# A change to a kernel

A Trainium2 kernel in Tile. Each change is traced through the code before it is run; then its result is given, and at the end why.

## The inputs

From the reference program:

~~~python
D_MODEL = 1024
BATCH = 1
SEQ = 256
DEPTH = 4
CTX_LEN = 256
GRID_W = 64
N_MIXERS = 3
N_SGU_LAYERS = (DEPTH + 2) // 3
N_RWKV_LAYERS = (DEPTH + 1) // 3
N_MLA_LAYERS = DEPTH // 3
RMS_EPS = 1e-6
SGU_WIDTH = 2 * D_MODEL
SGU_CHUNK = 128
SGU_GROUPS = 8
SGU_GROUP_W = SGU_WIDTH // SGU_GROUPS
RWKV_HEAD = 64
RWKV_WIDTH = D_MODEL
RWKV_HEADS = RWKV_WIDTH // RWKV_HEAD
RWKV_DECAY_LORA = 64
RWKV_ICLR_LORA = 64
RWKV_LN_EPS = 64e-5
RWKV_N_LERP = 6
MLA_HEADS = 16
MLA_NOPE = 128
MLA_ROPE = 64
MLA_QK_DIM = MLA_NOPE + MLA_ROPE
MLA_VDIM = 128
MLA_Q_RANK = 768
MLA_KV_RANK = 256
MLA_WIDTH = MLA_HEADS * MLA_VDIM
MLA_QBLOCK = 128
MLA_SCALE = MLA_QK_DIM ** -0.5
ROPE_BASE = 10000.0
ROPE_FREQS_PER_AXIS = MLA_ROPE // 4
kernel_name = 'hybrid_sgu_rwkv7_mla_dit_trunk'
~~~

The reference program's inputs, by name, type and shape:

~~~text
x: float32 [1, 256, 1024]
c: float32 [1, 1024]
ctx: float32 [1, 256, 1024]
c_ctx: float32 [1024]
ada_w: float32 [4, 1024, 3072]
ada_b: float32 [4, 3072]
sgu_w_in: float32 [2, 1024, 6144]
sgu_gain: float32 [2, 2048]
sgu_w_s: float32 [2, 8, 128, 128]
sgu_b_s: float32 [2, 8, 128]
sgu_w_out: float32 [2, 2048, 1024]
rwkv_mu: float32 [1, 6, 1024]
rwkv_w_in: float32 [1, 4, 1024, 1024]
rwkv_w_lora1: float32 [1, 2, 1024, 64]
rwkv_w_lora2: float32 [1, 2, 64, 1024]
rwkv_w0: float32 [1, 2, 1024]
rwkv_a_lora1: float32 [1, 2, 1024, 64]
rwkv_a_lora2: float32 [1, 2, 64, 1024]
rwkv_a0: float32 [1, 2, 1024]
rwkv_k_k: float32 [1, 1024]
rwkv_k_a: float32 [1, 1024]
rwkv_r_k: float32 [1, 16, 64]
rwkv_ln_gain: float32 [1, 1024]
rwkv_ln_bias: float32 [1, 1024]
rwkv_w_out: float32 [1, 1024, 1024]
mla_w_in: float32 [1, 1024, 3136]
mla_q_norm: float32 [1, 768]
mla_kv_norm: float32 [1, 256]
mla_w_uq: float32 [1, 768, 3072]
mla_w_ukv: float32 [1, 256, 4096]
mla_qk_gain_q: float32 [1, 192]
mla_qk_gain_k: float32 [1, 192]
mla_w_out: float32 [1, 2048, 1024]
~~~

## The kernel

This version passes the check below. Parts that the changes do not touch are left out, as marked.

~~~python
from contextlib import ExitStack
import numpy as np
import concourse.bass as bass
import concourse.tile as tile
from concourse import mybir
F32 = mybir.dt.float32
F32R = mybir.dt.float32r
AF = mybir.ActivationFunctionType
ALU = mybir.AluOpType
AX = mybir.AxisListType
PSUM = bass.MemoryType.PSUM
D = 1024
KD = 8
T = 512
# ... lines 15 to 24 left out
def layout(inp):
# ... lines 26 to 43 left out
    for c, nm in enumerate("rkvz"):
        o["rw_" + nm] = fm_tiles(a["rwkv_w_in"][0, c], 8, 2)
    o["rw_o"] = fm_tiles(a["rwkv_w_out"][0], 8, 2)
    for nm in "wa":
# ... lines 48 to 54 left out
    o["masks"] = np.tile(np.concatenate([strict, incl], 1), (2, 1))
# ... lines 56 to 83 left out
def body(tc, I, out, upto=4, dbg=None):
    nc = tc.nc
    ctx = ExitStack()
    const = ctx.enter_context(tc.tile_pool(name="const", bufs=1))
    V, S, PE = nc.vector, nc.scalar, nc.tensor
    def ps(name, tag=None):
        tag = tag or env["ps"][0][0]
        return env["pp"].tile([128, 512], F32, tag=tag, name=name, bufs=dict(env["ps"])[tag])
    def pool(stack, name, **kw):
        return stack.enter_context(tc.tile_pool(name=name, bufs=1, reuse_waits="tile", **kw))
    def act_set(name):
        tc.keep_in_program_order(S.preload_act_table_set(name))
    def interleave(*flows):
        flows = [iter(f) for f in flows]
        while flows:
            for f in list(flows):
                if next(f, flows) is flows:
                    flows.remove(f)
    env = {}
    def at(name, dtype=F32, shape=(128, 512)):
        if shape[1] <= 256 and env["nb"]:
            return env["a"].tile(list(shape), dtype, tag="b", name=name, bufs=env["nb"])
        return env["a"].tile(list(shape), dtype, tag="a", name=name, bufs=env["na"])
# ... lines 107 to 128 left out
    ident = load("ident", I["ident"], [128, 128])
# ... lines 130 to 135 left out
    def wload(src, n=2048):
# ... lines 137 to 147 left out
    S.activation(th, cond, AF.Tanh, scale=0.5)
    V.scalar_tensor_tensor(out=th, in0=th, scalar=1.0, in1=cond, op0=ALU.add, op1=ALU.mult)
    V.tensor_scalar(scp[:, :, 0:2], th, 0.5, None, ALU.mult)
    mods = [const.tile([128, 24, 2], F32, name=f"mod{i}") for i in range(4)]
    def ada_first(chunks):
        pt = ps("adaT")
        for n in chunks:
# ... lines 155 to 159 left out
            pm = ps("adap")
# ... lines 161 to 203 left out
    def sq_add(k, t0):
# ... lines 205 to 207 left out
        else:
            sq = accp.tile([128, T], F32, tag="sq", name="sq", bufs=2)
# ... lines 210 to 213 left out
    def rsqrt_bc(dst, src, scale, bias):
        S.activation(dst, src, AF.Ln, scale=scale, bias=bias)
        S.activation(dst, dst, AF.Exp, scale=-0.5)
# ... lines 217 to 222 left out
    def norm_mod(m, t0, hs):
        r = norm_rstd(t0)
        for k in range(KD):
# ... lines 226 to 229 left out
            split(h[:, t0:T], hs[k][:, :, t0:T])
    def pair(name, n=T):
        return env["a"].tile([128, 2, n], F32R, tag="p" if n == T else "a", name=name, bufs=env["npair"] if n == T else env["na"])
    def split(src, x):
        S.copy(x[:, 0], src)
        V.tensor_tensor(x[:, 1], src, x[:, 0], ALU.subtract)
# ... lines 236 to 243 left out
    def both(p, n, name="pb"):
        t = at(name, shape=(128, n))
        S.copy(t, p[:, 0:n])
        if n == 256:
            V.tensor_tensor(t, t, p[:, 256:512], ALU.add)
        return t
    def out_proj(src, sT, m, t0, sq=True, done=None):
        for o in range(KD):
            p = ps("op")
            if o % 2 == 0:
                hi, lo = wload(src[o // 2])
            for k in range(8):
                sl = slice((k * 2 + o % 2) * 128, (k * 2 + o % 2 + 1) * 128)
                mm3(p, hi[:, sl], lo[:, sl], sT[k], k == 0, k == 7)
            if t0:
                for c in range(2):
                    V.scalar_tensor_tensor(out=xT[:, o, t0:T], in0=p[:, c * 256:c * 256 + 256], scalar=m[:, 16 + o, 1:2],
                                           in1=xT[:, o, t0:T], op0=ALU.mult, op1=ALU.add)
            else:
                for c, a, b in segs(t0):
                    V.scalar_tensor_tensor(out=xT[:, o, a:b], in0=p[:, a:b], scalar=m[:, 16 + o, c:c + 1],
                                           in1=xT[:, o, a:b], op0=ALU.mult, op1=ALU.add)
            if sq:
# ... lines 267 to 269 left out
    def sgu(j, m, t0, done=None, mid=None):
        n = T - t0
        tbs = list(range(t0 // 128, 4))
        hs = [pair("hp") for _ in range(KD)]
        gain = load(f"sgu_gain{j}", I[f"sgu_gain{j}"], [128, 16])
        ws = env["a"].tile([128, 8, 128], F32, tag="ws", name="ws")
        nc.sync.dma_start(out=ws, in_=I[f"sgu_ws{j}"])
        bs = env["a"].tile([128, 8, 128], F32, tag="bs", name="bs")
        nc.sync.dma_start(out=bs, in_=I[f"sgu_bs{j}"])
# ... lines 279 to 282 left out
        norm_mod(m, t0, hs)
        ss = const.tile([128, 4, 4], F32, tag="ss", name="ss")
        v = {}
        for c in range(4):
            pv = {tb: ps("pv") for tb in tbs}
            for half in range(2):
                whi, wlo = wload(I[f"sgu_v{j}"][c * 2 + half])
                for kk in range(4):
                    k = half * 4 + kk
                    for tb in tbs:
                        sl = slice(tb * 128, tb * 128 + 128)
                        ws_ = slice(kk * 512, kk * 512 + 512)
                        PE.matmul(pv[tb], hs[k][:, 0, sl], whi[:, ws_], start=k == 0, stop=False)
                        PE.matmul(pv[tb], hs[k][:, 0, sl], wlo[:, ws_], start=False, stop=False)
                        PE.matmul(pv[tb], hs[k][:, 1, sl], whi[:, ws_], start=False, stop=k == 7)
            for tb in tbs:
                if tb % 2 == 0:
                    v2 = env["a"].tile([128, 2, T], F32, tag="p", name="v", bufs=env["npair"])
                v[c, tb] = v2[:, tb % 2, :]
                S.activation(v[c, tb], pv[tb], AF.Gelu_apprx_tanh)
                sq = at("vsq")
                S.activation(sq, v[c, tb], AF.Square, accum_out=ss[:, tb, c:c + 1])
# ... lines 305 to 307 left out
        V.tensor_reduce(out=rs[:, t0 // 128:], in_=ss[:, t0 // 128:, :], op=ALU.add, axis=AX.X)
        rsqrt_bc(rs[:, t0 // 128:], rs[:, t0 // 128:], 1.0 / 2048, eps)
# ... lines 310 to 314 left out
        for g in range(8):
            pu, pz = [], []
            for nm, dst in (("u", pu), ("z", pz)):
                whi, wlo = wload(I[f"sgu_{nm}{j}"][g])
                for b in range(2):
                    p = ps("p" + nm)
                    for k in range(KD):
                        sl = slice(k * 256 + b * 128, k * 256 + b * 128 + 128)
                        mm3(p, whi[:, sl], wlo[:, sl], hs[k][:, :, t0:T], k == 0, k == 7)
                    dst.append(both(p, 256, nm) if n == 256 else p)
            for b in range(2):
                pm = ps("pm")
                for i, tb in enumerate(tbs):
                    d0 = g * 256 + b * 128
                    PE.matmul(pm[:, i * 128:(i + 1) * 128], v[d0 // 512, tb][:, d0 % 512:d0 % 512 + 128], ws[:, g, :],
                              start=True, stop=True)
                q = g * 2 + b
                tz, gu, mx = at("tz", shape=(128, n)), at("gu", shape=(128, n)), at("mx", shape=(128, n))
                S.activation(tz, pz[b], AF.Tanh, scale=0.5)
                V.scalar_tensor_tensor(out=tz, in0=tz, scalar=1.0, in1=pz[b], op0=ALU.add, op1=ALU.mult)
                S.activation(gu, pu[b], AF.Gelu_apprx_tanh)
                V.tensor_tensor(gu, gu, tz, ALU.mult)
                V.scalar_tensor_tensor(out=mx.rearrange("p (c q) -> p c q", c=nb),
                                       in0=pm[:, 0:n].rearrange("p (c q) -> p c q", c=nb), scalar=gh[:, q:q + 1],
                                       in1=bh[:, g, None, :].to_broadcast([128, nb, 128]), op0=ALU.mult, op1=ALU.add)
# ... lines 340 to 342 left out
                sT.append(s)
            if g % 4 == 3:
                last = g == 7
                out_proj(I[f"sgu_o{j}"][4 * (g // 4):4 * (g // 4) + 4], sT, m, t0, sq=last and j == 0, done=done if last else None)
                sT = []
    KAPPA2 = 0.5 * float(np.exp(-0.5))
    def rwkv(m):
        vec = load("rw_vec", I["rw_vec"], [128, 15, 8])
        masks = load("masks", I["masks"], [128, 128])
        bd = load("bd", I["bd"], [128, 128])
        bdm = const.tile([128, 128], F32, name="bdm")
        V.tensor_scalar(bdm, bd, 1.0 / 64, None, ALU.mult)
        half = const.tile([128, 5, 8], F32, name="half")
        V.tensor_scalar(half[:, 0:4, :], vec[:, 6:10, :], 0.5, None, ALU.mult)
        V.tensor_scalar(half[:, 4, :], vec[:, 11, :], 0.5, None, ALU.mult)
        kab = const.tile([128, 8], F32, name="kab")
        V.tensor_scalar(kab, half[:, 4, :], -1.0, 1.0, ALU.mult, ALU.add)
        eps12 = const.tile([128, 1], F32, name="eps12")
        nc.gpsimd.memset(eps12, 1e-12)
        epsln = const.tile([128, 1], F32, name="epsln")
        nc.gpsimd.memset(epsln, 64e-5)
        lstack = ExitStack()
        lp = pool(lstack, "rkv", side="right")
        wl = lp.tile([128, T], F32, name="wl")
        al = lp.tile([128, T], F32, name="al")
        dp = lstack.enter_context(tc.tile_pool(name="dram", bufs=1, space=bass.MemoryType.DRAM))
        spill = {}
        hstack = ExitStack()
        with phase("1", 5, 16):
            hx = pool(hstack, "hx", side="right")
            hp, xx = [], []
            rstd = norm_rstd(0)
            for k in range(KD):
                p = hx.tile([128, 2, 258], F32, tag="hp", name="hp", bufs=8)
                nc.gpsimd.memset(p[:, :, 0:258:257], 0.0)
                t = at("t")
                V.tensor_tensor(t, xT[:, k, :], rstd, ALU.mult)
                for c in range(2):
                    S.activation(p[:, c, 1:257], t[:, c * 256:(c + 1) * 256], AF.Identity, scale=m[:, 8 + k, c:c + 1], bias=m[:, k, c:c + 1])
                x = hx.tile([128, 2, 256], F32, tag="xx", name="xx", bufs=8)
                V.tensor_tensor(x, p[:, :, 0:256], p[:, :, 2:258], ALU.add)
                V.scalar_tensor_tensor(out=x, in0=x, scalar=0.5, in1=p[:, :, 1:257], op0=ALU.mult, op1=ALU.subtract)
                hp.append(p)
                xx.append(x)
            def lerp(c):
                res = []
                for k in range(KD):
                    t = at("xs")
                    V.scalar_tensor_tensor(out=t.rearrange("p (c t) -> p c t", c=2), in0=xx[k], scalar=vec[:, c, k:k + 1],
                                           in1=hp[k][:, :, 1:257], op0=ALU.mult, op1=ALU.add)
                    x = pair("xs")
                    split(t, x)
                    res.append(x)
                return res
            def proj(src, ob, n, xs, evac):
                for o in range(n):
                    if o % ob == 0:
                        hi, lo = wload(src[o // ob], 1024 * ob)
                    p = ps("pj")
                    for k in range(KD):
                        sl = slice((k * ob + o % ob) * 128, (k * ob + o % ob + 1) * 128)
                        mm3(p, hi[:, sl], lo[:, sl], xs[k], k == 0, k == KD - 1)
                    evac(o, p)
            proj(I["rw_w1"], 1, 1, lerp(4), lambda o, p: S.activation(wl, p, AF.Tanh))
            proj(I["rw_a1"], 1, 1, lerp(5), lambda o, p: S.copy(al, p))
            def keep(nm):
                def f(o, p):
                    t = hx.tile([128, T], F32, tag="ev", name="ev", bufs=4)
                    if nm == "z":
                        S.activation(t, p, AF.Tanh, scale=0.5)
# ... lines 413 to 428 stand in the diff
        cmask = st("cmask", [128, 8, 64], 1)
        nc.gpsimd.memset(cmask, 1.0)
        nc.gpsimd.memset(cmask[:, :, 0:1], 0.0)
# ... lines 432 to 577 stand in the diff
            for s in range(1, 31):
                n = 31 - s
                tv = tmp[:, 0:n * s].rearrange("p (t j) -> p t j", t=n)
# ... lines 581 to 607 stand in the diff
                        q = 64 * h
                        PE.matmul(px[q:q + 32, uu * 32:uu * 32 + 32], GT[q + 32:q + 64, u, :], X[q + 32:q + 64, u, 32:64],
                                  start=True, stop=True, tile_position=(q + 32, q))
# ... lines 611 to 678 stand in the diff
                S.activation(y, y, AF.Identity, scale=vec[:, 13, o:o + 1], bias=vec[:, 14, o:o + 1])
                V.tensor_tensor(y, y, f["bonus"][pr], ALU.add)
# ... lines 681 to 695 stand in the diff
                t = at("s")
                nc.sync.dma_start(out=t, in_=spill["s", o])
                sT[o] = pair("s")
                split(t, sT[o])
            out_proj(I["rw_o"], sT, m, 0)
        lstack.close()
    def mla(m):
        with phase("2", 0, 0, 2, psum=(("pA", 4), ("pB", 4))):
            ep = env["a"]
            def tl(tag, shape, bufs, dtype=F32):
                return ep.tile(list(shape), dtype, tag=tag, name=tag, bufs=bufs)
            q256 = [128, 256]
            vec = tl("vec", [128, 12], 1)
            nc.sync.dma_start(out=vec, in_=I["ml_vec"])
            rope = tl("rope", [128, 2, 256], 1)
            nc.sync.dma_start(out=rope, in_=I["rope"])
            swap = tl("swap", [128, 128], 1)
            nc.sync.dma_start(out=swap, in_=I["swap"])
            lsc = tl("lsc", [128, 1], 1)
            nc.gpsimd.memset(lsc, float(-0.5 * np.log(192.0)))
            X = slice(256, 512)
            hs = [[None] * KD for c in range(2)]
            r = norm_rstd(0, tl("lt", [128, T], 3))
            act_set("exp_and_others")
            for k in range(KD):
                h = tl("lt", [128, T], 3)
                V.tensor_tensor(h, xT[:, k, :], r, ALU.mult)
                for c, a, b in segs(0)[::-1]:
                    hs[c][k] = tl("hx" if c else "s", [128, 2, 256], 8 if c else 16, F32R)
                    S.activation(h[:, a:b], h[:, a:b], AF.Identity, scale=m[:, 8 + k, c:c + 1], bias=m[:, k, c:c + 1])
                    split(h[:, a:b], hs[c][k])
            hx = hs[1]
            def mm256(w, ob, o, xs, dst):
                p = ps("fm", "pA")
                for k, x in enumerate(xs):
                    sl = slice((k * ob + o) * 128, (k * ob + o + 1) * 128)
                    mm3(p, w[0][:, sl], w[1][:, sl], x, k == 0, k == len(xs) - 1)
                S.copy(dst, p[:, 0:256])
                V.tensor_tensor(dst, dst, p[:, 256:512], ALU.add)
            def latent(blocks, g0, width, n, tag):
                acc = None
                for b in blocks:
                    sq = tl("lt", [128, T], 3)[:, 0:n]
                    S.activation(sq, b, AF.Square)
                    if acc is None:
                        acc = sq
                    else:
                        V.tensor_tensor(acc, acc, sq, ALU.add)
                p = ps("lss", "pB")
                PE.matmul(p[:, 0:n], ones, acc, start=True, stop=True)
                r = tl("e", [128, T], 2)[:, 0:n]
                rsqrt_bc(r, p[:, 0:n], 1.0 / width, eps)
                res = []
                for i, b in enumerate(blocks):
                    V.scalar_tensor_tensor(out=b, in0=b, scalar=vec[:, g0 + i:g0 + i + 1], in1=r, op0=ALU.mult, op1=ALU.mult)
                    x = tl(tag, [128, 2, n], len(blocks), F32R)
                    split(b, x)
                    res.append(x)
                return res
            zs = []
            for t in range(8):
                w = wload(I["ml_z"][t])
                for o in range(2):
# ... lines 759 to 761 left out
                    S.activation(tz, z, AF.Tanh, scale=0.5)
                    V.scalar_tensor_tensor(out=z, in0=tz, scalar=1.0, in1=z, op0=ALU.add, op1=ALU.mult)
                    zs.append(z)
            act_set("natural_log_exp_and_others")
            cq = []
            for t in range(3):
                w = wload(I["ml_cq"][t])
                for o in range(2):
                    if o == 0:
                        cv = tl("v", [128, 2, 256], 4)
                    cq.append(cv[:, o])
                    mm256(w, 2, o, hx, cq[-1])
            w = wload(I["ml_ckv"][0])
            ckv = []
            for o in range(2):
                ckv.append(tl("s", [128, T], 16))
                for c in range(2):
                    mm256(w, 2, o, hs[c], ckv[-1][:, c * 256:c * 256 + 256])
            w = wload(I["ml_kr"][0], 1024)
            kr = tl("s", [128, T], 16)
            for c in range(2):
                mm256(w, 1, 0, hs[c], kr[:, c * 256:c * 256 + 256])
# ... lines 784 to 786 left out
            S.activation(krs, kr[0:64], AF.Square)
            krg = tl("krg", [128, T], 1)
            S.activation(krg, kr, AF.Identity, scale=vec[:, 11:12])
            def rotate(dst, src):
                p = ps("sw", "pA")
                PE.matmul(p[:, 0:256], swap, src, start=True, stop=True)
                t = tl("t1", q256, 5)
                V.tensor_tensor(t, p[:, 0:256], rope[:, 1], ALU.mult)
                V.tensor_tensor(dst, src, rope[:, 0], ALU.mult)
                V.tensor_tensor(dst, dst, t, ALU.add)
            krr = tl("t1", q256, 5)
            rotate(krr, krg[:, X])
            V.tensor_copy(krg[:, X], krr)
            def project(g, d):
                w = wload(I["ml_kv"][g], 1792)
                kss, d["kn"], kraw = [], [], []
                d["krh"] = tl("hx", [128, T], 8)
                for hh in range(2):
                    p = ps("kn", "pA")
                    for k in range(2):
                        sl = slice(k * 256 + hh * 128, k * 256 + hh * 128 + 128)
                        mm3(p, w[0][:, sl], w[1][:, sl], ckv[k], k == 0, k == 1)
                    t = tl("hx", [128, T], 8)
                    S.copy(t, p)
                    sq = tl("lt", [128, T], 3)
                    S.activation(sq, t, AF.Square)
                    V.tensor_tensor(sq[0:64], sq[0:64], krs, ALU.add)
                    p = ps("kss", "pA")
                    PE.matmul(p, ones, sq, start=True, stop=True)
                    kss.append(p)
                    kraw.append(t)
                    yield
                d["v"] = []
                for tb in range(4):
                    if tb % 2 == 0:
                        p = ps("pv", "pA")
                        t = tl("v", [128, 2, 256], 4)
                    for k in range(2):
                        sl, ws = slice(tb * 128, tb * 128 + 128), slice(512 + k * 256, 768 + k * 256)
# ... lines 826 to 829 left out
                    if tb % 2:
                        S.copy(t.rearrange("p a b -> p (a b)"), p)
                        yield
                    d["v"].append(t[:, tb % 2])
                for hh in range(2):
                    hf = slice(64 * hh, 64 * hh + 64)
                    r = tl("lt", [128, T], 3)
                    rsqrt_bc(r, kss[hh], 1.0 / 192, eps)
                    V.scalar_tensor_tensor(out=kraw[hh], in0=kraw[hh], scalar=vec[:, 10:11], in1=r, op0=ALU.mult, op1=ALU.mult)
                    d["kn"].append(kraw[hh])
                    V.tensor_tensor(d["krh"][hf], krg[hf], r[hf], ALU.mult)
                    yield
                qo, ro, qrs = tl("qo", q256, 2), tl("qr", q256, 2), tl("t1", q256, 5)
                wq = (w[0][:, 1024:1792], w[1][:, 1024:1792])
                mm256(wq, 1, 0, cq, qo)
                S.activation(qrs, qo, AF.Square)
                S.activation(qo, qo, AF.Identity, scale=vec[:, 9:10])
                yield
                rotate(ro, qo)
                d["qo"], d["qr"], d["qn"] = qo, ro, []
                yield
                w = wload(I["ml_qn"][g], 1536)
                pq = ps("qss", "pA")
                for hh in range(2):
                    hf = slice(64 * hh, 64 * hh + 64)
                    t = tl("qn", q256, 4)
                    mm256(w, 2, hh, cq, t)
                    sq = tl("t1", q256, 5)
                    S.activation(sq, t, AF.Square)
                    V.tensor_tensor(sq[hf], sq[hf], qrs[hf], ALU.add)
                    for qb in range(2):
                        PE.matmul(pq[:, hh * 2 + qb:hh * 2 + qb + 1], sq[:, qb * 128:qb * 128 + 128], ones[:, 0:1], start=True, stop=True)
                    S.activation(t, t, AF.Identity, scale=vec[:, 8:9])
                    d["qn"].append(t)
                    yield
                rq = tl("rq", [128, 4], 2)
                S.activation(rq, pq[:, 0:4], AF.Ln, scale=1.0 / 192, bias=eps)
                S.activation(rq, rq, AF.Exp, scale=-0.5, bias=lsc)
                d["rq"] = rq
                yield
            sT = []
            def attend(g, d):
                rq = d["rq"]
                for hh in range(2):
                    hf = slice(64 * hh, 64 * hh + 64)
                    pT = tl("pT", [128, 4, 256], 2)
                    pt = []
                    for qb in range(2):
                        qs = slice(qb * 128, qb * 128 + 128)
                        j = hh * 2 + qb
                        p = ps("sc", "pB")
# ... lines 881 to 889 left out
                        dg = tl("dg", [128, 128], 3)
# ... lines 891 to 908 left out
            nxt = {}
            interleave(project(0, nxt))
            for g in range(8):
                cur, nxt = nxt, {}
# ... lines 913 to 950 left out
~~~

## The check

Each version is built for the chip and then run in the instruction-level simulator with its race detector on. The run must end, and the outputs must be finite and agree with the reference within bounds. A version can fail by a data race, a semaphore race, a deadlock, NaN or inf, wrong values, a read of memory that it has not written, or a refusal by the build. The simulator fills memory that was never written with NaN and refuses most reads of bytes that still belong to an earlier tile. Tile gives a tile its slot at its first write; tiles of one tag take their slots in the order in which the code first writes them, while other ready work may be reordered; a deadlock over slots is found when the kernel is built.

## Change 1, to the kernel above

~~~diff
--- before.py
+++ after.py
@@ -413,16 +413,27 @@
                         V.scalar_tensor_tensor(out=t, in0=t, scalar=1.0, in1=p, op0=ALU.add, op1=ALU.mult)
                     else:
                         S.copy(t, p)
+                    if nm == "k":
+                        kk, sq = at("kk"), at("kksq")
+                        S.activation(kk, p, AF.Identity, scale=vec[:, 10, o:o + 1])
+                        S.activation(sq, kk, AF.Square)
+                        q = ps("kks")
+                        PE.matmul(q, bd, sq, start=True, stop=True)
+                        rsqrt_bc(sq, q, 1.0, eps12)
+                        V.tensor_tensor(kk, kk, sq, ALU.mult)
+                        spill["kk", o] = dp.tile([128, T], F32, name=f"kk{o}")
+                        nc.sync.dma_start(out=spill["kk", o], in_=kk)
                     spill[nm, o] = dp.tile([128, T], F32, name=f"{nm}{o}")
                     nc.sync.dma_start(out=spill[nm, o], in_=t)
                 return f
+            act_set("natural_log_exp_and_others")
             for c, nm in ((1, "k"), (0, "r"), (2, "v"), (3, "z")):
                 proj(I["rw_" + nm], 2, 8, lerp(c), keep(nm))
             hstack.close()
         sT = [None] * KD
         sstack = ExitStack()
         sp = pool(sstack, "scan")
-        env["ps"] = (("ps", 8),)
+        env["ps"] = (("f", 2), ("s", 2), ("t", 1), ("c", 3))
         env["pp"] = pool(sstack, "pscan", space=PSUM)
         def st(tag, shape, bufs, dtype=F32):
             return sp.tile(list(shape), dtype, tag=tag, name=tag, bufs=bufs)
@@ -432,146 +443,101 @@
         Pt = [st(f"P{i}", [128, 8, 65], 1) for i in range(2)]
         for p in Pt:
             nc.gpsimd.memset(p[:, :, 0:1], 1.0)
-        Xb = [st(f"X{i}", [128, 32, 64], 1) for i in range(1)]
-        for x in Xb:
-            for h in range(2):
-                nc.gpsimd.memset(x[64 * h + 32:64 * h + 64, :, 0:32], 0.0)
         def rev(t, n):
             v = t.rearrange("p (s t) -> p s t", s=2)
             return v[:, :, ::-1] if n else v
         def seg(t):
             return t.rearrange("p (s t) -> p s t", s=2)
-        NF, NU = 15, 28
-        def features(g, f, pr):
-            w2 = {}
-            for nm in "wa":
-                w2[nm] = st("w2" + nm, [128, 128], 2)
-                nc.sync.dma_start(out=w2[nm], in_=I[f"rw_{nm}2"][:, (g * 2 + pr) * 128:(g * 2 + pr + 1) * 128])
-            def fetch(nm, o):
-                t = st("f", [128, T], NF)
-                nc.sync.dma_start(out=t, in_=spill[nm, o])
-                return t
-            o = g * 2 + pr
-            fs = slice(0, 128)
-            ko, ro, vo = fetch("k", o), fetch("r", o), fetch("v", o)
-            kk = st("f", [128, T], NF)
-            S.activation(kk, ko, AF.Identity, scale=vec[:, 10, o:o + 1])
-            sq = st("f", [128, T], NF)
-            S.activation(sq, kk, AF.Square)
-            p = ps("kks")
-            PE.matmul(p, bd, sq, start=True, stop=True)
-            rsqrt_bc(sq, p, 1.0, eps12)
-            V.tensor_tensor(kk, kk, sq, ALU.mult)
-            kd = []
-            for n in range(2):
-                lane = n * 2 + pr
-                pw, pa = ps("pw"), ps("pa")
-                PE.matmul(pw, w2["w"][64 * n:64 * n + 64, fs], wl[64 * n:64 * n + 64, :], start=True, stop=True)
-                PE.matmul(pa, w2["a"][64 * n:64 * n + 64, fs], al[64 * n:64 * n + 64, :], start=True, stop=True)
-                tw, ta = st("f", [128, T], NF), st("f", [128, T], NF)
-                S.activation(rev(tw, n), seg(pw), AF.Tanh, scale=0.5, bias=half[:, n, o:o + 1])
-                S.activation(rev(ta, n), seg(pa), AF.Tanh, scale=0.5, bias=half[:, 2 + n, o:o + 1])
-                V.tensor_scalar(tw, tw, 1.0, None, ALU.add)
-                c = st("f", [128, T], NF)
-                V.tensor_tensor_scan(c, cmask.rearrange("p c t -> p (c t)"), tw, 0.0, ALU.mult, ALU.add)
-                P = Pt[n]
-                S.activation(P[:, :, 1:65], c.rearrange("p (c t) -> p c t", c=8), AF.Exp, scale=-KAPPA2)
-                S.activation(c, c, AF.Exp, scale=KAPPA2)
-                nc.gpsimd.tensor_copy(f["PC"][:, lane, :], P[:, :, 64])
-                ar = st("AR", [128, 8, 2, 64], 5)
-                c8 = lambda x: x.rearrange("p (c t) -> p c t", c=8)
-                ar4 = ar.rearrange("p (s c) a t -> p s c a t", s=2)
-                P4 = P.rearrange("p (s c) t -> p s c t", s=2)
-                def r4(x):
-                    return rev(x, n).rearrange("p s (c t) -> p s c t", c=4)
-                for sgm in range(2):
-                    V.tensor_tensor(ar4[:, sgm, :, 0, :], r4(kk)[:, sgm], P4[:, sgm, :, 0:64], ALU.mult)
-                    V.tensor_tensor(ar4[:, sgm, :, 1, :], r4(ro)[:, sgm], P4[:, sgm, :, 1:65], ALU.mult)
-                f["AR"][lane] = ar
-                B, K = st("f", [128, T], NF), st("f", [128, T], NF)
-                V.scalar_tensor_tensor(out=seg(B), in0=seg(ta), scalar=1.0, in1=rev(kk, n), op0=ALU.add, op1=ALU.mult)
-                V.scalar_tensor_tensor(out=B, in0=B, scalar=-0.5, in1=c, op0=ALU.mult, op1=ALU.mult)
-                S.activation(ta, ta, AF.Identity, scale=half[:, 4, o:o + 1], bias=kab[:, o:o + 1])
-                V.tensor_tensor(seg(ta), seg(ta), rev(ko, n), ALU.mult)
-                V.tensor_tensor(K, ta, c, ALU.mult)
-                kd.append(ta)
-                f["B"][lane], f["K"][lane] = B, K
-                if n == 0:
-                    f["v"][lane] = vo
-                else:
-                    vr = st("f", [128, T], NF)
-                    S.copy(seg(vr), rev(vo, 1))
-                    f["v"][lane] = vr
-            V.tensor_tensor(seg(kd[0]), seg(kd[0]), rev(kd[1], 1), ALU.add)
-            V.scalar_tensor_tensor(out=kd[0], in0=kd[0], scalar=vec[:, 12, o:o + 1], in1=ro, op0=ALU.mult, op1=ALU.mult)
-            p = ps("bon")
-            PE.matmul(p, bd, kd[0], start=True, stop=True)
-            b = st("bonus", [128, T], 2)
-            V.tensor_tensor(b, p, vo, ALU.mult)
-            f["bonus"][pr] = b
-        def scores(f, sc, pr):
-            EA, ER, BK, UV, H0 = sc
-            lanes = [pr, 2 + pr]
-            for i2 in range(4):
-                ER[pr, i2] = st("u", [128, 2, 2, 2, 64], NU)
-                UV[pr, i2] = st("u", [128, 2, 2, 2, 64], NU)
-                pv = ps("pv")
-                pv4 = pv[:, 0:256].rearrange("p (i n k) -> p i n k", i=2, n=2)
-                pe = [ps("pe") for h in range(2)]
-                pe5 = [p.rearrange("p (i n a t) -> p i n a t", i=2, n=2, a=2) for p in pe]
-                for ii in range(2):
-                    i = i2 * 2 + ii
-                    ts = slice(i * 64, i * 64 + 64)
-                    for n, l in enumerate(lanes):
-                        for kind in range(2):
-                            for h in range(2):
-                                hs, os_ = slice(64 * h, 64 * h + 64), slice(64 - 64 * h, 128 - 64 * h)
-                                src = f["BK"[kind]][l]
-                                PE.matmul(pe5[h][(hs, os_)[kind], ii, n], src[hs, ts], f["AR"][l][hs, i, :, :], start=True, stop=True)
+        NF = 9
+        H = [slice(0, 64), slice(64, 128)]
+        def features(g, f):
+            for pr in range(2):
+                o = g * 2 + pr
+                w2 = {}
+                for nm in "wa":
+                    w2[nm] = st("w2" + nm, [128, 128], 2)
+                    nc.sync.dma_start(out=w2[nm], in_=I[f"rw_{nm}2"][:, o * 128:(o + 1) * 128])
+                def fetch(nm, tag="f", n=NF):
+                    t = st(tag, [128, T], n)
+                    nc.sync.dma_start(out=t, in_=spill[nm, o])
+                    return t
+                ko, ro, kk, vo = fetch("k"), fetch("r"), fetch("kk"), fetch("v", "v", 6)
+                kd = []
+                for n in range(2):
+                    lane = n * 2 + pr
+                    pw = ps("pw", "f")
+                    PE.matmul(pw, w2["w"][H[n], :], wl[H[n], :], start=True, stop=True)
+                    tw = st("f", [128, T], NF)
+                    S.activation(rev(tw, n), seg(pw), AF.Tanh, scale=0.5, bias=half[:, n, o:o + 1])
+                    nc.gpsimd.tensor_scalar(tw, tw, 1.0, None, ALU.add)
+                    pa = ps("pa", "f")
+                    PE.matmul(pa, w2["a"][H[n], :], al[H[n], :], start=True, stop=True)
+                    ta = st("f", [128, T], NF)
+                    S.activation(rev(ta, n), seg(pa), AF.Tanh, scale=0.5, bias=half[:, 2 + n, o:o + 1])
+                    yield
+                    c = st("f", [128, T], NF)
+                    c8 = c.rearrange("p (c t) -> p c t", c=8)
+                    V.tensor_tensor_scan(c, cmask.rearrange("p c t -> p (c t)"), tw, 0.0, ALU.mult, ALU.add)
+                    P = Pt[n]
+                    S.activation(P[:, :, 1:65], c8, AF.Exp, scale=-KAPPA2)
+                    S.activation(c, c, AF.Exp, scale=KAPPA2)
+                    nc.gpsimd.tensor_copy(f["PC"][:, lane, :], P[:, :, 64])
+                    yield
+                    def r4(x):
+                        return rev(x, n).rearrange("p s (c t) -> p s c t", c=4)
+                    for sg in range(2):
+                        ar = st("AR", [128, 4, 2, 64], 12)
+                        V.tensor_tensor(ar[:, :, 0, :], r4(kk)[:, sg], P[:, sg * 4:sg * 4 + 4, 0:64], ALU.mult)
+                        V.tensor_tensor(ar[:, :, 1, :], r4(ro)[:, sg], P[:, sg * 4:sg * 4 + 4, 1:65], ALU.mult)
+                        f["AR"][lane, sg] = ar
+                    yield
+                    b = tw
+                    V.scalar_tensor_tensor(out=seg(b), in0=seg(ta), scalar=1.0, in1=rev(kk, n), op0=ALU.add, op1=ALU.mult)
+                    S.activation(ta, ta, AF.Identity, scale=half[:, 4, o:o + 1], bias=kab[:, o:o + 1])
+                    yield
+                    V.tensor_tensor(seg(ta), seg(ta), rev(ko, n), ALU.mult)
+                    kd.append(ta)
+                    b4, c4, k4 = (x.rearrange("p (s c t) -> p s c t", s=2, c=4) for x in (b, c, ta))
+                    for sg in range(2):
+                        bk = st("BK", [128, 4, 2, 64], 12)
                         for h in range(2):
-                            hs, os_ = slice(64 * h, 64 * h + 64), slice(64 - 64 * h, 128 - 64 * h)
-                            PE.matmul(pv4[os_, ii, n], f["v"][l][hs, ts], ident[hs, hs], start=True, stop=True)
-                for h in range(2):
-                    ea = EA[h].rearrange("p (i n r) t -> p i n r t", n=2, r=2)
-                    mk = lambda a: masks[:, None, a * 64:a * 64 + 64].to_broadcast([128, 2, 64])
-                    for ii in range(2):
-                        V.tensor_tensor(ea[:, i2 * 2 + ii, :, pr, :], pe5[h][:, ii, :, 0, :], mk(0), ALU.mult)
-                    V.tensor_tensor(ER[pr, i2][:, h].rearrange("p i n t -> p (i n) t"),
-                                    pe5[h][:, :, :, 1, :].rearrange("p i n t -> p (i n) t"),
-                                    masks[:, None, 64:128].to_broadcast([128, 4, 64]), ALU.mult)
-                S.copy(UV[pr, i2][64:128, 0], pv4[64:128])
-                S.copy(UV[pr, i2][0:64, 1], pv4[0:64])
-            for i4 in range(2):
-                pt = [ps("pbk") for h in range(2)]
-                pt4 = [p.rearrange("p (i n k) -> p i n k", i=4, n=2) for p in pt]
-                for ii in range(4):
-                    ts = slice((i4 * 4 + ii) * 64, (i4 * 4 + ii) * 64 + 64)
-                    for n, l in enumerate(lanes):
-                        for kind in range(2):
-                            for h in range(2):
-                                hs, os_ = slice(64 * h, 64 * h + 64), slice(64 - 64 * h, 128 - 64 * h)
-                                PE.matmul(pt4[h][(hs, os_)[kind], ii, n], f["BK"[kind]][l][hs, ts], ident[hs, hs], start=True, stop=True)
-                for h in range(2):
-                    BK[pr, h, i4] = st("u", [128, 4, 2, 64], NU)
-                    S.copy(BK[pr, h, i4], pt4[h])
-                ph = ps("ph")
-                ph4 = ph.rearrange("p (i n k) -> p i n k", i=4, n=2)
-                for ii in range(4):
-                    i = i4 * 4 + ii
-                    for n, l in enumerate(lanes):
+                            nc.gpsimd.tensor_tensor(bk[H[h], :, h, :], k4[H[h], sg], c4[H[h], sg], ALU.mult)
+                            V.scalar_tensor_tensor(out=bk[H[h], :, 1 - h, :], in0=b4[H[h], sg], scalar=-0.5, in1=c4[H[h], sg],
+                                                   op0=ALU.mult, op1=ALU.mult)
+                        f["BK"][lane, sg] = bk
+                    if n == 0:
+                        f["v"][lane] = vo
+                    else:
+                        vr = st("v", [128, T], 6)
+                        S.copy(seg(vr), rev(vo, 1))
+                        f["v"][lane] = vr
+                    yield
+                    pn = ps("nab", "f")
+                    for i in range(8):
                         for h in range(2):
-                            hs, os_ = slice(64 * h, 64 * h + 64), slice(64 - 64 * h, 128 - 64 * h)
-                            PE.matmul(ph4[hs, ii, n], EA[h][os_, i * 4 + l, :], UV[pr, i // 2][os_, h, i % 2, n], start=True, stop=True)
-                H0[pr, i4] = st("u", [128, 4, 2, 64], NU)
-                S.copy(H0[pr, i4], ph4)
-        def inverse(g, EA):
+                            bk, ar = f["BK"][lane, i // 4], f["AR"][lane, i // 4]
+                            PE.matmul(pn[H[h], i * 64:i * 64 + 64], bk[H[h], i % 4, 1 - h, :], ar[H[h], i % 4, 0, :], start=True, stop=True)
+                    S.copy(f["X"][:, lane * 8:lane * 8 + 8, :], pn.rearrange("p (i t) -> p i t", i=8))
+                    yield
+                V.tensor_tensor(seg(kd[0]), seg(kd[0]), rev(kd[1], 1), ALU.add)
+                V.scalar_tensor_tensor(out=kd[0], in0=kd[0], scalar=vec[:, 12, o:o + 1], in1=ro, op0=ALU.mult, op1=ALU.mult)
+                p = ps("bon", "f")
+                PE.matmul(p, bd, kd[0], start=True, stop=True)
+                b = st("bonus", [128, T], 3)
+                V.tensor_tensor(b, p, vo, ALU.mult)
+                f["bonus"][pr] = b
+                yield
+        def inverse(f):
+            X = f["X"]
             Dm = st("Dm", [128, 32, 32], 1)
             Tm = st("Tm", [128, 32, 32], 1)
             tmp = st("tmp", [128, 256], 1)
             for h in range(2):
                 for hf in range(2):
                     q = 64 * h + 32 * hf
-                    V.transpose(Dm[q:q + 32], EA[h][q:q + 32, :, 32 * hf:32 * hf + 32].rearrange("p u t -> p t u"))
+                    V.transpose(Dm[q:q + 32], X[q:q + 32, :, 32 * hf:32 * hf + 32].rearrange("p u t -> p t u"))
+                nc.gpsimd.memset(X[64 * h + 32:64 * h + 64, :, 0:32], 0.0)
+            yield
             V.tensor_copy(Tm, Dm)
             dg = Tm.rearrange("p t s -> p (t s)")[:, 0:1024:33]
             V.tensor_scalar(dg, dg, 1.0, None, ALU.add)
@@ -581,27 +547,32 @@
                 V.tensor_tensor(tv, Dm[:, s + 1:32, s:s + 1].to_broadcast([128, n, s]),
                                 Tm[:, s:s + 1, 0:s].to_broadcast([128, n, s]), ALU.mult)
                 V.tensor_tensor(Tm[:, s + 1:32, 0:s], Tm[:, s + 1:32, 0:s], tv, ALU.add)
-            X = Xb[0]
+                if s % 2:
+                    yield
             T11 = st("T11", [128, 32, 32], 1)
+            for h in range(2):
+                q = 64 * h
+                V.transpose(T11[q:q + 32].rearrange("p u s -> p s u"), Tm[q:q + 32].rearrange("p t s -> p s t"))
+            yield
             for h in range(2):
                 for hf in range(2):
                     q = 64 * h + 32 * hf
                     V.transpose(X[q:q + 32, :, 32 * hf:32 * hf + 32].rearrange("p u t -> p t u"), Tm[q:q + 32])
-                q = 64 * h
-                V.transpose(T11[q:q + 32].rearrange("p u s -> p s u"), Tm[q:q + 32].rearrange("p t s -> p s t"))
+                yield
             GT = st("Dm", [128, 32, 32], 1)
             for b in range(2):
-                pg = ps("pg")
+                pg = ps("pg", "f")
                 for uu in range(16):
                     u = b * 16 + uu
                     for h in range(2):
                         q = 64 * h
-                        PE.matmul(pg[q + 32:q + 64, uu * 32:uu * 32 + 32], EA[h][q:q + 32, u, 32:64], T11[q:q + 32, u, :],
+                        PE.matmul(pg[q + 32:q + 64, uu * 32:uu * 32 + 32], X[q:q + 32, u, 32:64], T11[q:q + 32, u, :],
                                   start=True, stop=True, tile_position=(q, q + 32))
                 for h in range(2):
                     q = 64 * h + 32
                     S.copy(GT[q:q + 32, b * 16:b * 16 + 16, :], pg[q:q + 32, :].rearrange("p (u s) -> p u s", u=16))
-                px = ps("px")
+                yield
+                px = ps("px", "f")
                 for uu in range(16):
                     u = b * 16 + uu
                     for h in range(2):
@@ -611,68 +582,114 @@
                 for h in range(2):
                     q = 64 * h
                     S.copy(X[q:q + 32, b * 16:b * 16 + 16, 32:64], px[q:q + 32, :].rearrange("p (u s) -> p u s", u=16))
-            return X
-        def chain(g, f, sc, X):
-            EA, ER, BK, UV, H0 = sc
-            Y = st("Y", [128, 4, T], 1)
-            Sst = [None, None]
+                yield
+        mask4 = masks[:, None, :].to_broadcast([128, 4, 128])
+        def operands(f, i2, d):
+            for pr in range(2):
+                pe = [ps("pe", "s") for h in range(2)]
+                for ii in range(2):
+                    i = i2 * 2 + ii
+                    for n in range(2):
+                        l = n * 2 + pr
+                        for h in range(2):
+                            j = ii * 2 + n
+                            bk, ar = f["BK"][l, i // 4], f["AR"][l, i // 4]
+                            PE.matmul(pe[h][:, j * 128:j * 128 + 128], bk[H[h], i % 4, :, :], ar[H[h], i % 4, :, :], start=True, stop=True)
+                for h in range(2):
+                    e = st("E", [128, 2, 2, 2, 64], 8)
+                    V.tensor_tensor(e.rearrange("p i n a t -> p (i n) (a t)"), pe[h].rearrange("p (j t) -> p j t", j=4), mask4, ALU.mult)
+                    d["E", pr, h] = e
+                yield
+            uv = d["uv"] = st("UV", [128, 2, 2, 4, 64], 2)
+            pv = ps("pv", "t")
+            for l in range(4):
+                PE.matmul(pv[:, l * 128:l * 128 + 128], f["v"][l][:, i2 * 128:i2 * 128 + 128], ident, start=True, stop=True)
+            pv4 = pv.rearrange("p (l h v) -> p l h v", l=4, h=2)
+            for ii in range(2):
+                for h in range(2):
+                    S.copy(uv[H[h], h, ii], pv4[H[ii], :, h, :])
+            yield
+            d["bk"] = st("BKT", [128, 2, 4, 2, 64], 2)
+            for ii in range(2):
+                i = i2 * 2 + ii
+                pb = ps("pbk", "t")
+                for l in range(4):
+                    PE.matmul(pb[:, l * 128:l * 128 + 128], f["BK"][l, i // 4][:, i % 4, :, :], ident, start=True, stop=True)
+                S.copy(d["bk"][:, ii].rearrange("p l h k -> p (l h k)"), pb)
+                yield
+        def chain(f, Y):
+            X = f["X"]
+            s0 = None
+            nxt = {}
+            yield from operands(f, 0, nxt)
+            LH = [(l, h) for l in range(4) for h in range(2)]
             for i in range(8):
                 i2, ii = i // 2, i % 2
-                for pr in range(2):
-                    lanes = [pr, 2 + pr]
-                    h0 = H0[pr, i // 4][:, i % 4]
-                    s0 = Sst[pr]
-                    p2 = lambda nm: ps(nm)[:, 0:128].rearrange("p (n v) -> p n v", n=2)
-                    heads = [(n, l, h, slice(64 * h, 64 * h + 64)) for n, l in enumerate(lanes) for h in range(2)]
-                    uv, bk, er = UV[pr, i2], [BK[pr, h, i // 4] for h in range(2)], ER[pr, i2]
+                if ii == 0:
+                    d, nxt = nxt, {}
+                    ahead = operands(f, i2 + 1, nxt) if i2 < 3 else iter(())
+                e = lambda l, h: d["E", l % 2, h][:, ii, l // 2]
+                uv, bk = d["uv"], d["bk"]
+                q4 = lambda p: p[:, 0:256].rearrange("p (l v) -> p l v", l=4)
+                pz = q4(ps("pz", "c"))
+                for l, h in LH:
+                    PE.matmul(pz[H[h], l], e(l, h)[H[h], 0, :], uv[H[h], h, ii, l], start=True, stop=s0 is None)
                     if s0 is not None:
-                        pz = p2("pz")
-                        for n, l, h, hs in heads:
-                            PE.matmul(pz[hs, n], f["AR"][l][hs, i, 0, :], s0[hs, n], start=True, stop=True)
-                        Z = st("Z", [128, 2, 64], 4)
-                        V.tensor_tensor(Z, pz, h0, ALU.add)
+                        PE.matmul(pz[H[h], l], f["AR"][l, i // 4][H[h], i % 4, 0, :], s0[H[h], l], start=False, stop=True)
+                Z = st("Z", [128, 4, 64], 2)
+                V.tensor_copy(Z, pz)
+                next(ahead, None)
+                yield
+                pu = q4(ps("pu", "c"))
+                for l, h in LH:
+                    PE.matmul(pu[H[1 - h], l], X[H[h], l * 8 + i, :], Z[H[h], l], start=True, stop=True)
+                S.copy(uv[H[1], 0, ii], pu[H[1]])
+                V.tensor_copy(uv[H[0], 1, ii], pu[H[0]])
+                next(ahead, None)
+                yield
+                if i < 7:
+                    pd = q4(ps("pd", "c"))
+                    for l, h in LH:
+                        PE.matmul(pd[H[h], l], bk[:, ii, l, h, :], uv[:, h, ii, l], start=True, stop=True)
+                    sn = st("S", [128, 4, 64], 3)
+                    pcb = f["PC"][:, :, i:i + 1].to_broadcast([128, 4, 64])
+                    if s0 is not None:
+                        V.tensor_tensor(sn, pd, s0, ALU.add)
+                        V.tensor_tensor(sn, sn, pcb, ALU.mult)
                     else:
-                        Z = h0
-                    pu = p2("pu")
-                    for n, l, h, hs in heads:
-                        PE.matmul(pu[hs, n], X[hs, i * 4 + l, :], Z[hs, n], start=True, stop=True)
-                    S.copy(uv[0:64, 0, ii], pu[0:64])
-                    V.tensor_copy(uv[64:128, 1, ii], pu[64:128])
-                    if i < 7:
-                        pd = p2("pd")
-                        for n, l, h, hs in heads:
-                            PE.matmul(pd[hs, n], bk[h][:, i % 4, n], uv[:, h, ii, n], start=True, stop=True)
-                        Sn = st("S", [128, 2, 64], 6)
-                        pcb = f["PC"].rearrange("p (n r) c -> p n r c", n=2)[:, :, pr, i:i + 1].to_broadcast([128, 2, 64])
-                        if s0 is not None:
-                            V.tensor_tensor(Sn, pd, s0, ALU.add)
-                            V.tensor_tensor(Sn, Sn, pcb, ALU.mult)
-                        else:
-                            V.tensor_tensor(Sn, pd, pcb, ALU.mult)
-                    py = [ps("py")[:, 0:64] for n in range(2)]
+                        V.tensor_tensor(sn, pd, pcb, ALU.mult)
+                next(ahead, None)
+                yield
+                py = q4(ps("py", "c"))
+                for l, h in LH:
                     if s0 is not None:
-                        for n, l, h, hs in heads:
-                            PE.matmul(py[n][hs], s0[hs, n], f["AR"][l][hs, i, 1, :], start=True, stop=False)
-                    for n, l, h, hs in heads:
-                        PE.matmul(py[n][hs], uv[:, h, ii, n], er[:, h, ii, n], start=s0 is None, stop=True)
-                    for n, l in enumerate(lanes):
-                        S.copy(Y[:, l, i * 64:i * 64 + 64], py[n])
-                    if i < 7:
-                        Sst[pr] = Sn
-            return Y
+                        PE.matmul(py[H[h], l], s0[H[h], l], f["AR"][l, i // 4][H[h], i % 4, 1, :], start=True, stop=False)
+                    PE.matmul(py[H[h], l], uv[:, h, ii, l], e(l, h)[:, 1, :], start=s0 is None, stop=True)
+                S.copy(Y.rearrange("p l (i t) -> p l i t", i=8)[:, :, i, :], py)
+                if i < 7:
+                    s0 = sn
+                next(ahead, None)
+                yield
         def finish(g, f, Y):
+            ys, zs = [], []
             for pr in range(2):
                 o = g * 2 + pr
-                z = st("fin", [128, T], 3)
+                z = st("fin", [128, T], 4)
                 nc.sync.dma_start(out=z, in_=spill["z", o])
-                y = st("fin", [128, T], 3)
+                y = st("fin", [128, T], 4)
                 V.tensor_tensor(seg(y), seg(Y[:, pr, :]), rev(Y[:, 2 + pr, :], 1), ALU.add)
-                pm = ps("pmean")
+                pm = ps("pmean", "f")
                 PE.matmul(pm, bdm, y, start=True, stop=True)
                 V.tensor_tensor(y, y, pm, ALU.subtract)
-                sq = st("fin", [128, T], 3)
+                ys.append(y)
+                zs.append(z)
+                yield
+            for pr in range(2):
+                o = g * 2 + pr
+                y, z = ys[pr], zs[pr]
+                sq = st("f", [128, T], NF)
                 S.activation(sq, y, AF.Square)
-                pq = ps("pvar")
+                pq = ps("pvar", "f")
                 PE.matmul(pq, bdm, sq, start=True, stop=True)
                 rsqrt_bc(sq, pq, 1.0, epsln)
                 V.tensor_tensor(y, y, sq, ALU.mult)
@@ -681,15 +698,20 @@
                 V.scalar_tensor_tensor(out=y, in0=y, scalar=0.5, in1=z, op0=ALU.mult, op1=ALU.mult)
                 spill["s", o] = dp.tile([128, T], F32, name=f"s{o}")
                 nc.sync.dma_start(out=spill["s", o], in_=y)
+                yield
+        def prepare(g, f):
+            f.update(AR={}, BK={}, v={}, bonus={}, PC=st("PC", [128, 4, 8], 2), X=st("X", [128, 32, 64], 2))
+            yield from features(g, f)
+            yield from inverse(f)
+        nxt = {}
+        interleave(prepare(0, nxt))
+        last = ()
         for g in range(4):
-            f = {"AR": [None] * 4, "B": [None] * 4, "K": [None] * 4, "PC": st("PC", [128, 4, 8], 2), "bonus": [None] * 2, "v": [None] * 4}
-            sc = ([st("EA", [128, 32, 64], 2) for h in range(2)], {}, {}, {}, {})
-            for pr in range(2):
-                features(g, f, pr)
-                scores(f, sc, pr)
-            X = inverse(g, sc[0])
-            Y = chain(g, f, sc, X)
-            finish(g, f, Y)
+            f, nxt = nxt, {}
+            Y = st("Y", [128, 4, T], 1)
+            interleave(chain(f, Y), prepare(g + 1, nxt) if g < 3 else (), last)
+            last = finish(g, f, Y)
+        interleave(last)
         sstack.close()
         with phase("1o", 6, 8):
             for o in range(KD):
~~~

### Trace

1. The hunks, in order.
 - Phase 1 `keep("k")`: adds kk and sq (`at`, tag "a"), a PSUM tile "kks", DRAM tile `kk{o}`, and a table preload.
 - PSUM tags: ("ps", 8) becomes f 2, s 2, t 1, c 3.
 - `features`: a generator with "f" at 9, "v" 6, "AR" 12, "BK" 12. New `pn` scores go to `f["X"]`. The old `scores` and EA go.
 - `inverse`: works on X in place; T11 moves earlier and the memset of X moves in here.
 - `operands` and `chain`: E, UV, BKT, Z and S rebuilt, all but E with four lanes per tile.
 - `finish`: a generator, with sq in tag "f".
 - Driver: `prepare(g + 1)`, `chain(g)` and `finish(g - 1)` are interleaved.

2. Phase 1. `S.activation(kk, p, ...)` reads the projection PSUM, and sq is formed from kk. `PE.matmul(q, bd, sq, ...)` writes q before `rsqrt_bc(sq, q, 1.0, eps12)`. eps12 is memset earlier. `spill["kk", o]` is written for o = 0..7 and later fetched under the same key. Every byte has a writer before its reader, so this closes.

3. Space. PSUM: 2+2+1+3 = 8 banks of 2 KiB, exactly full. SBUF per partition, changed tags. Old: f 30, u 56, AR 20, EA 16, X 8, Y 8, Z 2, S 3, bonus 4, fin 6 = 153 KiB. New: f 18, v 12, AR 24, BK 24, X 16, E 16, UV 8, BKT 8, Z 2, S 3, Y 8, bonus 6, fin 8 = 153 KiB. No growth.

4. Could slots deadlock? AR holds 8 tiles for g plus 4 for pr 0 of g+1. pr 1 of g+1 needs the sg = 0 tiles of g, freed after chain step i = 3, and chain(g) takes nothing from prepare(g+1). Bonus holds 2 for g plus 1. The fourth waits for `finish(g)`, emitted in the next interleave. Meanwhile PSUM "bon" holds one of the two "f" banks, leaving one for pg, px, pw, pa, pmean and pvar in turn; the SBUF "f" tiles of that pair are already released, since kd[0] is free once the bon matmul has run. `finish(g)` needs Y(g), fin slots from finish(g-1), and sq behind c of g+2, none of which waits for that bonus. Given allocation from a free pool, no cycle appears.

5. BK layout against the halves of uv. For h = 0: `bk[H[0], :, 0]` is K and `bk[H[0], :, 1]` is B, so `pe[0]` rows 0..63 are K scores and 64..127 B scores. `uv[H[0], 0, ii]` holds v and `uv[H[1], 0, ii]` takes `pu[H[1]]`. For h = 1 both swap. In `pb`, matmul with ident gives rows (a, t) and columns (h, k); `bk[:, ii, l, h, :]` for h = 0 has K in rows 0..63 and B in 64..127, matching uv. The state update agrees with the old arithmetic.

6. PSUM groups. pz puts four lanes in one bank, each `start=True` followed directly by its accumulating matmul. The Trainium skill's PSUM page says a first matmul clears the bits of the whole bank on the quadrants it writes, so two open groups would break. In printed order, (l, h) ends before (l+1, h) starts, and py does likewise. h = 0 and h = 1 of pz and pu come from different row tiles, but write different quadrants. The groups hold in that order.

7. Copies `S.copy(uv[H[h], h, ii], pv4[H[ii], :, h, :])` with ii ≠ h read partitions from 64 and write from 0, or read from 0 and write from 64. One input, both starts on a quadrant; the Trainium skill states no rule against this. The GpSimd operands (tw, k4, c4, bk) are all SBUF, so the bar on PSUM operands does not refuse that engine there.

8. The strict mask. Does X receive masked scores? Old: `V.tensor_tensor(ea[:, i2 * 2 + ii, :, pr, :], pe5[h][:, ii, :, 0, :], mk(0), ALU.mult)`, so EA was zero for s ≥ t. New: `pn[H[h], i * 64:...]` is B by AR part 0, and `S.copy(f["X"][:, lane * 8:lane * 8 + 8, :], pn.rearrange(...))` is a plain copy. `mask4` is applied only to E. So X[s, u, t] holds the full 64×64 product, diagonal and s > t included.

9. Does `inverse` discard those entries? `V.transpose(Dm[q:q + 32], X[...])` gives Dm[u, t, s] = X[s, u, t] for all 32×32. The memset clears only X rows 32..63, columns 0..31 of each half, the off-diagonal lower block. Then `V.tensor_copy(Tm, Dm)` copies everything, and `dg` adds 1 to index 0, 33, 66, ..., 1023, so the diagonal becomes 1 + N[t, t], not 1.
 - s = 1: writes Tm[2:32, 0:1] from Dm[2:32, 1] and Tm[1, 0:1].
 - s = 15: writes Tm[16:32, 0:15].
 - s = 30: writes Tm[31, 0:30].
 Only entries below the diagonal are read and written, so these come out right; the diagonal and upper triangle keep raw scores.

10. Do those entries reach an output? `V.transpose(X[q:q + 32, :, 32 * hf:...], Tm[q:q + 32])` writes both diagonal blocks back in full, and T11 takes the first of them as well, into GT and px. Then `PE.matmul(pu[H[1 - h], l], X[H[h], l * 8 + i, :], Z[H[h], l], ...)` sums over all s. No later line multiplies X by a mask. N[t, t] is −0.5(1+ta)·kk·kk weighted by P and c, generally not zero, since kk is normalised per head. So every u is wrong, in all lanes and chunks.

11. Finite or not? For s > t the raw entry scales as P[t]·c[s]; tw lies in 0..2 and KAPPA2 ≈ 0.303, so over 31 steps at most about e^18.8, 1.5e8. Z[s] from the old state carries P[s], cancelling c[s]. In the state update the later factor PC likewise offsets c. Y can be off by large factors, but its square is far below 3e38. Finite wrong numbers are the likelier form; no NaN source appears, as all of X, Tm and T11 is written before it is read.

12. Weighing. The lost strict mask is certain on every schedule and enters all eight head pairs, through norm and gate into the residual. The 64-wide norm does not undo a wrong mixture over time. The slot chain on bonus and the partition-shifting copies are lesser, only possible risks. The forecast is that the run ends with finite outputs that miss the reference.

Verdict before the run: it gives wrong values (chance of passing: 4 in 100).

### Result

The version produced NaN or inf.

~~~text
NonfiniteError: dt.float32@fin_5934_set:[[512, 128], [1, 512]]_acted has 1699 nonfinite elements, 2.59246826171875%
~~~

## Trying a fix

Steps 8 to 10 found it: the copy into `f["X"]` drops the strict mask. The 1699 nonfinite elements, 2.592 percent of a 128 by 512 `fin` tile, likely are squares of huge y, so step 11's finite forecast fell short. The copy must mask again.

~~~diff
--- before.py
+++ after.py
@@ -518,5 +518,6 @@
                             bk, ar = f["BK"][lane, i // 4], f["AR"][lane, i // 4]
                             PE.matmul(pn[H[h], i * 64:i * 64 + 64], bk[H[h], i % 4, 1 - h, :], ar[H[h], i % 4, 0, :], start=True, stop=True)
-                    S.copy(f["X"][:, lane * 8:lane * 8 + 8, :], pn.rearrange("p (i t) -> p i t", i=8))
+                    V.tensor_tensor(f["X"][:, lane * 8:lane * 8 + 8, :], pn.rearrange("p (i t) -> p i t", i=8),
+                                    masks[:, None, 0:64].to_broadcast([128, 8, 64]), ALU.mult)
                     yield
                 V.tensor_tensor(seg(kd[0]), seg(kd[0]), rev(kd[1], 1), ALU.add)
~~~

The first 64 columns of `masks` zero the diagonal and the entries with s above t, so `dg` becomes one, Tm stays triangular and the old arithmetic returns. One PSUM input and no new tile leave the slots and banks as they were. The remaining risk is a fault that the overflow hid, such as the order of the groups that share a bank in pz and py, or a race. A pass is likelier than not. Chance of passing: 83 in 100.

The patched version passed the check.

The pass confirms that the missing mask was the fault and shows no second one; the patched version was not run on a chip. It does not settle which operation first left the finite range. In this version `sq` in `finish` is `st("f", ...)`, and the `fin` tiles hold only `y` and `z`. `z` is computed as before, so the tile is likely `y`. The lines that build `strict` are left out, so that the first 64 columns of `masks` are strictly triangular is read from that name and from the old `mk(0)`. The patch cures the fault: X again holds strictly triangular products, and G in the upper right block is kept. No part of the change's plan is lost, but this evacuation of `pn` moves from ScalarE to VectorE.

## Why change 1 failed

The rule comes from the code before the change: `inverse` builds a unit triangular inverse, so it needs the strictly triangular part of each 64×64 block. Its loop writes only below the diagonal and clears nothing else in Tm. Before the change, `mk(0)` in the write of EA supplied those zeros. A chip would compute the same wrong matrix (not run); whether it also overflows is not shown.

The trace in hindsight. Steps 8 to 10 found the cause; step 11 drew the wrong outcome from it. It assumed that "Z[s] from the old state carries P[s], cancelling c[s]" bounds everything. But `pz` also accumulates `e(l, h)[H[h], 0, :]` against `uv`, whose recent values carry no small P[s], so c[s] stays uncancelled there. Nor did step 11 follow `sn` through the seven updates of the chain, or the raw T11 and Tm blocks through the products in GT and px. "no NaN source appears" covered only unwritten memory, not overflow. Its bound on Y, "its square is far below 3e38", was derived from nothing printed and is likely what failed. A blow-up could be seen as a real possibility from the code, though its size depends on the inputs.

Step 11 is also one step short: AR part 0 uses P from column 0, so s = 31, t = 0 spans 32 steps, about e^19.4 or 2.7e8, not e^18.8.

The bonus slots and shifting copies left open in step 12 stand unchanged in the patched version.

To carry over. When a change drops a triangular mask in front of an in-place inverse, check what the solver leaves in the diagonal and the other triangle. If those entries carry growing exponentials into a recurrence, weigh overflow before forecasting finite wrong values.
